# Start-up phase: queue and grouping of the first activation loads, count of warm-up matmuls, and timing of the first RMS statistic task

A Trainium2 kernel in Tile, reviewed for correctness before it was run.

## The reference

~~~python
import math
import jax
import jax.numpy as jnp
from jax import lax
import numpy as np
D_MODEL = 2048
BATCH = 1
SEQ = 256
DEPTH = 1
NSA_HEADS = 8
NSA_KV_GROUPS = 2
NSA_HPG = NSA_HEADS // NSA_KV_GROUPS
NSA_HEAD_DIM = 128
NSA_WIDTH = NSA_HEADS * NSA_HEAD_DIM
NSA_KV_WIDTH = NSA_KV_GROUPS * NSA_HEAD_DIM
CMP_BLOCK = 32
CMP_STRIDE = 16
CMP_HIDDEN = 256
SEL_BLOCK = 64
SEL_TOP_N = 16
SEL_FORCE = 1000.0
WINDOW = 512
NSA_QBLOCK = 32
GDN_HEADS = 8
GDN_HEAD_DIM = 128
GDN_WIDTH = GDN_HEADS * GDN_HEAD_DIM
CONV_WIDTH = 4
GDN_CHUNK = 64
REL_BUCKETS = 32
REL_MAX_DIST = 128
D_FF = 4 * D_MODEL
NORM_EPS = 1e-6
IN_SPLIT_SIZES = (NSA_WIDTH, 6 * NSA_KV_WIDTH, 3 * NSA_HEADS, 3 * GDN_WIDTH, GDN_WIDTH, GDN_HEADS, GDN_HEADS, 2 * D_MODEL)
IN_COLS = NSA_WIDTH + 6 * NSA_KV_WIDTH + 3 * NSA_HEADS + 3 * GDN_WIDTH + GDN_WIDTH + GDN_HEADS + GDN_HEADS + 2 * D_MODEL
kernel_name = 'hybrid_nsa_gdn_block'
def rms_norm(x, w):
    xf = x.astype(jnp.float32)
    y = xf * lax.rsqrt(jnp.mean(xf * xf, axis=-1, keepdims=True) + NORM_EPS)
    return (y * w.astype(jnp.float32)).astype(x.dtype)
def masked_softmax(s, valid):
    s = jnp.where(valid, s.astype(jnp.float32), -jnp.inf)
    m = jnp.max(s, axis=-1, keepdims=True)
    m = jnp.where(jnp.isfinite(m), m, 0.0)
    e = jnp.exp(s - m)
    return e / jnp.maximum(jnp.sum(e, axis=-1, keepdims=True), 1e-30)
def t5_bucket(dist):
    n = jnp.maximum(dist, 0)
    exact = REL_BUCKETS // 2
    nf = jnp.maximum(n, 1).astype(jnp.float32)
    large = exact + (jnp.log(nf / exact) / math.log(REL_MAX_DIST / exact) * (REL_BUCKETS - exact)).astype(jnp.int32)
    large = jnp.minimum(large, REL_BUCKETS - 1)
    return jnp.where(n < exact, n, large)
def rel_bias_grid(rel_table, dist):
    tq, tk = dist.shape
    b = rel_table[t5_bucket(dist)]
    return b.reshape(tq, tk, NSA_KV_GROUPS, NSA_HPG).transpose(2, 3, 0, 1)
def compress_tokens(kv, pe, w1, w2):
    b, s, g, dh = kv.shape
    n_sub = CMP_BLOCK // CMP_STRIDE
    n_cmp = s // CMP_STRIDE - n_sub + 1
    r = kv.reshape(b, s // CMP_STRIDE, CMP_STRIDE, g, dh)
    blocks = jnp.concatenate([r[:, j:j + n_cmp] for j in range(n_sub)], axis=2)
    blocks = blocks + pe[None, None, :, None, :]
    flat = blocks.transpose(0, 1, 3, 2, 4).reshape(b, n_cmp, g, CMP_BLOCK * dh)
    return jax.nn.gelu(flat @ w1) @ w2
def nsa_attention(q, kv, gate_logits, rel_table, pe_k, pe_v, w1_k, w2_k, w1_v, w2_v):
    b, s, _ = q.shape
    g_, j_, dh = NSA_KV_GROUPS, NSA_HPG, NSA_HEAD_DIM
    scale = dh ** -0.5
    q = q.reshape(b, s, g_, j_, dh)
    k_c, v_c, k_s, v_s, k_w, v_w = [t.reshape(b, s, g_, dh) for t in jnp.split(kv, 6, axis=-1)]
    kc = compress_tokens(k_c, pe_k, w1_k, w2_k)
    vc = compress_tokens(v_c, pe_v, w1_v, w2_v)
    n_cmp = kc.shape[1]
    n_sel = s // SEL_BLOCK
    top_n = min(SEL_TOP_N, n_sel)
    ks = k_s.reshape(b, n_sel, SEL_BLOCK, g_, dh).transpose(0, 3, 1, 2, 4)
    vs = v_s.reshape(b, n_sel, SEL_BLOCK, g_, dh).transpose(0, 3, 1, 2, 4)
    pad = ((0, 0), (WINDOW, 0), (0, 0), (0, 0))
    kw = jnp.pad(k_w, pad)
    vw = jnp.pad(v_w, pad)
    gates = jax.nn.sigmoid(gate_logits).reshape(b, s, g_, j_, 3)
    cmp_end = jnp.arange(n_cmp) * CMP_STRIDE + (CMP_BLOCK - 1)
    c_start = np.arange(n_cmp) * CMP_STRIDE
    s_start = np.arange(n_sel) * SEL_BLOCK
    cover = jnp.asarray(((c_start[:, None] <= s_start[None, :] + SEL_BLOCK - 1)
                         & (c_start[:, None] + CMP_BLOCK - 1 >= s_start[None, :])).astype(np.float32))
    sel_ids = jnp.arange(n_sel)
    rel_flat = rel_table.reshape(REL_BUCKETS, g_, j_).transpose(1, 0, 2).reshape(g_ * REL_BUCKETS, j_)
    group_off = jnp.arange(g_)[None, :, None, None, None] * REL_BUCKETS
    gather_blocks = jax.vmap(jax.vmap(lambda blk, ix: blk[ix]))
    def query_block(i):
        q0 = i * NSA_QBLOCK
        t = q0 + jnp.arange(NSA_QBLOCK)
        qb = lax.dynamic_slice_in_dim(q, q0, NSA_QBLOCK, axis=1)
        gb = lax.dynamic_slice_in_dim(gates, q0, NSA_QBLOCK, axis=1)
        dist_c = t[:, None] - cmp_end[None, :]
        s_c = jnp.einsum('btgjd,bngd->bgjtn', qb, kc) * scale + rel_bias_grid(rel_table, dist_c)
        p_c = masked_softmax(s_c, dist_c >= 0)
        o_c = jnp.einsum('bgjtn,bngd->btgjd', p_c.astype(vc.dtype), vc)
        imp = jnp.einsum('bgjtn,nm->btgm', p_c, cover)
        cur = t // SEL_BLOCK
        forced = (sel_ids[None, :] == 0) | (sel_ids[None, :] == cur[:, None]) | (sel_ids[None, :] == cur[:, None] - 1)
        causal_blk = sel_ids[None, :] <= cur[:, None]
        score = jnp.where(causal_blk[:, None, :], imp + jnp.where(forced, SEL_FORCE, 0.0)[:, None, :], -jnp.inf)
        top_val, top_idx = lax.top_k(score, top_n)
        top_idx = top_idx.transpose(0, 2, 1, 3)
        k_sel = gather_blocks(ks, top_idx)
        v_sel = gather_blocks(vs, top_idx)
        key_pos = top_idx[..., None] * SEL_BLOCK + jnp.arange(SEL_BLOCK)
        dist_s = t[None, None, :, None, None] - key_pos
        valid_s = jnp.isfinite(top_val).transpose(0, 2, 1, 3)[..., None] & (dist_s >= 0)
        bias_s = rel_flat[group_off + t5_bucket(dist_s)]
        s_s = jnp.einsum('btgjd,bgtnrd->bgjtnr', qb, k_sel) * scale + jnp.moveaxis(bias_s, -1, 2)
        n_keys = top_n * SEL_BLOCK
        p_s = masked_softmax(s_s.reshape(b, g_, j_, NSA_QBLOCK, n_keys),
                             valid_s.reshape(b, g_, 1, NSA_QBLOCK, n_keys))
        o_s = jnp.einsum('bgjtnr,bgtnrd->btgjd', p_s.reshape(s_s.shape).astype(v_sel.dtype), v_sel)
        kwb = lax.dynamic_slice_in_dim(kw, q0, WINDOW + NSA_QBLOCK, axis=1)
        vwb = lax.dynamic_slice_in_dim(vw, q0, WINDOW + NSA_QBLOCK, axis=1)
        kpos = q0 - WINDOW + jnp.arange(WINDOW + NSA_QBLOCK)
        dist_w = t[:, None] - kpos[None, :]
        valid_w = (dist_w >= 0) & (dist_w < WINDOW) & (kpos[None, :] >= 0)
        s_w = jnp.einsum('btgjd,bsgd->bgjts', qb, kwb) * scale + rel_bias_grid(rel_table, dist_w)
        p_w = masked_softmax(s_w, valid_w)
        o_w = jnp.einsum('bgjts,bsgd->btgjd', p_w.astype(vwb.dtype), vwb)
        return gb[..., 0:1] * o_c + gb[..., 1:2] * o_s + gb[..., 2:3] * o_w
    out = lax.map(query_block, jnp.arange(s // NSA_QBLOCK))
    return out.transpose(1, 0, 2, 3, 4, 5).reshape(b, s, NSA_WIDTH)
def causal_depthwise_conv(x, w):
    return lax.conv_general_dilated(x, w[:, None, :], window_strides=(1,), padding=[(CONV_WIDTH - 1, 0)],
                                    dimension_numbers=('NWC', 'WIO', 'NWC'), feature_group_count=x.shape[-1])
def l2_normalize(x):
    return x * lax.rsqrt(jnp.sum(x * x, axis=-1, keepdims=True) + NORM_EPS)
def gated_delta_rule(q, k, v, g, beta):
    b, s, h, dk = q.shape
    dv = v.shape[-1]
    c = GDN_CHUNK
    n = s // c
    q = l2_normalize(q) * dk ** -0.5
    k = l2_normalize(k)
    def chunks(t):
        return jnp.moveaxis(t.reshape(b, n, c, h, *t.shape[3:]), 3, 1)
    q, k, v, g, beta = (chunks(t) for t in (q, k, v, g, beta))
    g = jnp.cumsum(g, axis=-1)
    kb = k * beta[..., None]
    vb = v * beta[..., None]
    tri = jnp.tril(jnp.ones((c, c), dtype=bool))
    strict = jnp.tril(jnp.ones((c, c), dtype=bool), -1)
    diff = g[..., :, None] - g[..., None, :]
    decay = jnp.where(tri, jnp.exp(jnp.where(tri, diff, 0.0)), 0.0)
    lower = jnp.where(strict, jnp.einsum('bhncd,bhnsd->bhncs', kb, k) * decay, 0.0)
    eye = jnp.eye(c, dtype=q.dtype)
    tinv = lax.linalg.triangular_solve(eye + lower, jnp.broadcast_to(eye, lower.shape),
                                       left_side=True, lower=True, unit_diagonal=True)
    u = tinv @ vb
    w = tinv @ (kb * jnp.exp(g)[..., None])
    qk = jnp.einsum('bhncd,bhnsd->bhncs', q, k) * decay
    def step(state, inp):
        qn, kn, un, wn, gn, qkn = inp
        v_new = un - wn @ state
        o = (qn * jnp.exp(gn)[..., None]) @ state + qkn @ v_new
        g_last = gn[..., -1:]
        state = state * jnp.exp(g_last)[..., None] + jnp.einsum('bhck,bhcv->bhkv', kn * jnp.exp(g_last - gn)[..., None], v_new)
        return state, o
    xs = tuple(jnp.moveaxis(t, 2, 0) for t in (q, k, u, w, g, qk))
    state0 = jnp.zeros((b, h, dk, dv), q.dtype)
    _, o = lax.scan(step, state0, xs)
    return o.transpose(1, 0, 3, 2, 4).reshape(b, s, h, dv)
def gated_deltanet(qkv, z, a, bl, conv_w, a_log, dt_bias, norm_w):
    b, s, _ = qkv.shape
    dtype = qkv.dtype
    qkv = jax.nn.silu(causal_depthwise_conv(qkv, conv_w)).astype(jnp.float32)
    q, k, v = jnp.split(qkv, 3, axis=-1)
    shape = (b, s, GDN_HEADS, GDN_HEAD_DIM)
    beta = jax.nn.sigmoid(bl.astype(jnp.float32))
    g = -jnp.exp(a_log.astype(jnp.float32)) * jax.nn.softplus(a.astype(jnp.float32) + dt_bias.astype(jnp.float32))
    o = gated_delta_rule(q.reshape(shape), k.reshape(shape), v.reshape(shape), g, beta)
    o = o * lax.rsqrt(jnp.mean(o * o, axis=-1, keepdims=True) + NORM_EPS) * norm_w.astype(jnp.float32)
    o = o * jax.nn.silu(z.astype(jnp.float32)).reshape(shape)
    return o.reshape(b, s, GDN_WIDTH).astype(dtype)
def hybrid_layer(x, rel_table, ln1_w, w_in, pe_k, pe_v, w1_k, w2_k, w1_v, w2_v, conv_w, a_log, dt_bias,
                 gdn_norm_w, w_pa, w_pb, w_o, ln2_w, w_up, w_down):
    h = rms_norm(x, ln1_w)
    proj = h @ w_in
    offs = [int(o) for o in np.cumsum(IN_SPLIT_SIZES)[:-1]]
    nsa_q, nsa_kv, nsa_gate, gdn_qkv, gdn_z, gdn_a, gdn_b, merge = jnp.split(proj, offs, axis=-1)
    o_a = nsa_attention(nsa_q, nsa_kv, nsa_gate, rel_table, pe_k, pe_v, w1_k, w2_k, w1_v, w2_v)
    o_b = gated_deltanet(gdn_qkv, gdn_z, gdn_a, gdn_b, conv_w, a_log, dt_bias, gdn_norm_w)
    g_a, g_b = jnp.split(jax.nn.sigmoid(merge), 2, axis=-1)
    x = x + (g_a * (o_a @ w_pa) + g_b * (o_b @ w_pb)) @ w_o
    h = rms_norm(x, ln2_w)
    return x + jnp.square(jax.nn.relu(h @ w_up)) @ w_down
def setup_inputs(seed: int = 0) -> dict:
    key = jax.random.key(seed)
    k = jax.random.split(key, 21)
    f32 = jnp.float32
    L = DEPTH
    def normal(kk, shape, scale):
        return jax.random.normal(kk, shape, f32) * scale
    cmp_in = CMP_BLOCK * NSA_HEAD_DIM
    dt = jnp.exp(jax.random.uniform(k[12], (L, GDN_HEADS), f32, math.log(1e-3), math.log(1e-1)))
    return {
        'x': normal(k[0], (BATCH, SEQ, D_MODEL), 1.0),
        'rel_table': normal(k[1], (REL_BUCKETS, NSA_HEADS), 0.5),
        'ln1_w': 1.0 + normal(k[2], (L, D_MODEL), 0.02),
        'w_in': normal(k[3], (L, D_MODEL, IN_COLS), D_MODEL ** -0.5),
        'cmp_pe_k': normal(k[4], (L, CMP_BLOCK, NSA_HEAD_DIM), 0.1),
        'cmp_pe_v': normal(k[5], (L, CMP_BLOCK, NSA_HEAD_DIM), 0.1),
        'cmp_w1_k': normal(k[6], (L, cmp_in, CMP_HIDDEN), cmp_in ** -0.5),
        'cmp_w2_k': normal(k[7], (L, CMP_HIDDEN, NSA_HEAD_DIM), CMP_HIDDEN ** -0.5),
        'cmp_w1_v': normal(k[8], (L, cmp_in, CMP_HIDDEN), cmp_in ** -0.5),
        'cmp_w2_v': normal(k[9], (L, CMP_HIDDEN, NSA_HEAD_DIM), CMP_HIDDEN ** -0.5),
        'conv_w': normal(k[10], (L, CONV_WIDTH, 3 * GDN_WIDTH), CONV_WIDTH ** -0.5),
        'a_log': jnp.log(jax.random.uniform(k[11], (L, GDN_HEADS), f32, 1.0, 16.0)),
        'dt_bias': dt + jnp.log(-jnp.expm1(-dt)),
        'gdn_norm_w': 1.0 + normal(k[13], (L, GDN_HEAD_DIM), 0.02),
        'w_pa': normal(k[14], (L, NSA_WIDTH, D_MODEL), NSA_WIDTH ** -0.5),
        'w_pb': normal(k[15], (L, GDN_WIDTH, D_MODEL), GDN_WIDTH ** -0.5),
        'w_o': normal(k[16], (L, D_MODEL, D_MODEL), D_MODEL ** -0.5),
        'ln2_w': 1.0 + normal(k[17], (L, D_MODEL), 0.02),
        'w_up': normal(k[18], (L, D_MODEL, D_FF), D_MODEL ** -0.5),
        'w_down': normal(k[19], (L, D_FF, D_MODEL), D_FF ** -0.5),
        'ln_f_w': 1.0 + normal(k[20], (D_MODEL,), 0.02),
    }
def reference(x, rel_table, ln1_w, w_in, cmp_pe_k, cmp_pe_v, cmp_w1_k, cmp_w2_k, cmp_w1_v, cmp_w2_v, conv_w,
              a_log, dt_bias, gdn_norm_w, w_pa, w_pb, w_o, ln2_w, w_up, w_down, ln_f_w):
    for l in range(DEPTH):
        x = hybrid_layer(x, rel_table, ln1_w[l], w_in[l], cmp_pe_k[l], cmp_pe_v[l], cmp_w1_k[l], cmp_w2_k[l],
                         cmp_w1_v[l], cmp_w2_v[l], conv_w[l], a_log[l], dt_bias[l], gdn_norm_w[l],
                         w_pa[l], w_pb[l], w_o[l], ln2_w[l], w_up[l], w_down[l])
    return rms_norm(x, ln_f_w)
_drawn_inputs = setup_inputs
def setup_inputs(seed=0):
    import zlib
    import numpy as np
    out = dict(_drawn_inputs(seed))
    spreads = {}
    factors = {'ln1_w': 4.618,
     'cmp_pe_k': 23.29,
     'cmp_pe_v': 28.456,
     'gdn_norm_w': 8.0,
     'ln2_w': 12.946,
     'ln_f_w': 8.258,
     'rel_table': 3.308}
    for name, (base, spread) in spreads.items():
        noise = np.random.default_rng([zlib.crc32(name.encode()), seed]).standard_normal(out[name].shape)
        drawn = base * np.exp(spread * noise) if base else spread * noise
        out[name] = jnp.asarray(drawn.astype(out[name].dtype))
    for name, factor in factors.items():
        out[name] = (out[name] * factor).astype(out[name].dtype)
    return out
~~~

## The kernel before

This version passed the check below.

Parts that the change does not touch are left out, as marked.

~~~python
import math
from contextlib import ExitStack
import numpy as np
import concourse.bass as bass
import concourse.tile as tile
from concourse import mybir
import concourse._compat as _compat
def _warn_once_fixed(msg, *args, **kwargs):
    kwargs.pop("level", None)
_compat.warn_once_per_call_stack = _warn_once_fixed
_compat.log.warn_once_per_call_stack = _warn_once_fixed
F32 = mybir.dt.float32
FR = mybir.dt.float32r
BF = mybir.dt.bfloat16
AF = mybir.ActivationFunctionType
OP = mybir.AluOpType
AX = mybir.AxisListType
T = 256
D = 2048
KD = D // 128
H = 8
HD = 128
EPS = 1e-6
NEG = -1e30
NCMP = 15
LOOK = 6
NRAW = 6
VEC_LN, VEC_CONV, VEC_NORM, VEC_ADT, VEC_PE, VEC_W2 = 0, 48, 144, 145, 161, 225
NVEC = 737
SCALE = HD ** -0.5
class Unit:
    def __init__(self, src, gemm, evac=None, cols=2048, prep=None):
        self.src, self.gemm, self.evac, self.cols, self.prep = src, gemm, evac or {}, cols, prep
def build(tc, xt, lnv, vecs, rel, onehot, win, wsm, wc, wpab, wo, wup, wdn, out):
    nc = tc.nc
    ctx = ExitStack()
    V, S, G, PE = nc.vector, nc.scalar, nc.gpsimd, nc.tensor
    cst = ctx.enter_context(tc.tile_pool(name="cst", bufs=1))
    dram = ctx.enter_context(tc.tile_pool(name="dr", bufs=1, space=bass.MemoryType.DRAM))
    stream = ctx.enter_context(tc.tile_pool(name="stream", bufs=1))
    tmp = ctx.enter_context(tc.tile_pool(name="tmp", bufs=1))
    hold = ctx.enter_context(tc.tile_pool(name="hold", bufs=1))
    psum = ctx.enter_context(tc.tile_pool(name="psum", bufs=1, space=bass.MemoryType.PSUM))
    ctx.enter_context(tc.manual_schedule())
    def sideps(name="sp"):
        return psum.tile([128, 512], F32, name=name, tag="side", bufs=4)
    def gps(name="gp"):
        return psum.tile([128, 512], F32, name=name, tag="gemm", bufs=3)
    def act(o, i, f, **kw):
        return S.activation(o, i, f, **kw)
    raws = {}
    units = []
    blocks = []
    def load(u, q, n=2):
        un = units[u]
        w = un.cols // 4
        if q % 2 == 0:
            raws[u, q // 2] = stream.tile([128, 2 * w], F32, name="raw", tag="raw", bufs=NRAW)
        o = (q % 2) * w
        nc.sync.dma_start(out=raws[u, q // 2][:, o:o + n * w], in_=un.src[:, q * w:(q + n) * w])
    whs, wls = {}, {}
    def split(b):
        u, q = blocks[b]
        w = units[u].cols // 4
        raw = raws[u, q // 2]
        if units[u].prep:
            whs[b], wls[b] = raw, None
            return
        raw = raw[:, (q % 2) * w:(q % 2) * w + w]
        wt = stream.tile([128, 2 * w], FR, name="wt", tag="wt", bufs=LOOK + 1)
        c = 40 if units[u] is sm else w
        r, p = raw.rearrange("p (k c) -> p k c", c=c), wt.rearrange("p (k a c) -> p k a c", a=2, c=c)
        whs[b], wls[b] = (wt, None) if c < w else (wt[:, :w], wt[:, w:])
        if c < w:
            act(p[:, :, 0], r, AF.Copy)
            V.tensor_tensor(p[:, :, 1], r, p[:, :, 0].bitcast(F32), op=OP.subtract)
            return
        wh, wl = whs[b], wls[b]
        n = 2 if b == 0 else 1
        for i in range(n):
            c = slice(i * w // n, (i + 1) * w // n)
            act(wh[:, c], raw[:, c], AF.Copy)
            V.tensor_tensor(wl[:, c], raw[:, c], wh[:, c].bitcast(F32), op=OP.subtract)
            if b == 0:
                x_split(2 * i, 2)
    lnt = cst.tile([128, 3, KD], F32, name="lnt")
    nc.scalar.dma_start(out=lnt, in_=lnv)
    pool_a2 = tc.alloc_tile_pool(name="pa2", bufs=1)
    pool_x0 = tc.alloc_tile_pool(name="px0", bufs=1)
    xT = pool_x0.tile([128, KD, T], F32, name="xT")
    ln1, ln2, lnf = lnt[:, 0], lnt[:, 1], lnt[:, 2]
    xs = hold.tile([128, KD, 2 * T], FR, name="xs", tag="xs")
    vec = cst.tile([128, NVEC], F32, name="vec")
    ident = cst.tile([128, 128], F32, name="ident")
    identb = cst.tile([128, 128], BF, name="identb")
    ones = cst.tile([128, 128], F32, name="ones")
    tri = cst.tile([128, 128], F32, name="tri")
    strict = cst.tile([128, 128], F32, name="strict")
    maskneg = cst.tile([128, 128], BF, name="maskneg")
    ams = [[cst.tile([128, 2, 32 << lev], F32, name=f"am{i}{lev}") for lev in range(2)] for i in range(2)]
    bmask = cst.tile([128, 4, 32], F32, name="bmask")
    sq = cst.tile([128, 128], F32, name="sq")
    id32 = cst.tile([128, 32], F32, name="id32")
    half = cst.tile([128, 2], F32, name="half")
    mhalf = cst.tile([128, 2], F32, name="mhalf")
    pcs = [cst.tile([128, 2, 128], F32, name=f"pc{i}") for i in range(2)]
    kall = cst.tile([128, 2, 527], F32, name="kall")
    vall = cst.tile([128, 2, 2, 2, 128], F32, name="vall")
    vcp = cst.tile([128, 2, 128], F32, name="vcp")
    tabl = cst.tile([33, 8], F32, name="tabl")
    zs = cst.tile([128, T], F32, name="zs")
    R = cst.tile([128, T], F32, name="R")
    sqs = cst.tile([128, T], F32, name="sqs")
    gb = cst.tile([128, 2, 40], F32, name="gb")
    gg = cst.tile([128, 2, 8], F32, name="gg")
    eG = cst.tile([128, 8], F32, name="eG")
    neG = cst.tile([128, 8], F32, name="neG")
    eR = cst.tile([128, 8], F32, name="eR")
    tvec = dram.tile([8, 512], F32, name="tvec")
    tskew = dram.tile([128, 8, 512], F32, name="tskew")
    ldr = [[dram.tile([4, 16, 2, w], F32, name=f"ldr{i}{w}") for w in (32, 16)] for i in range(3)]
    G.memset(half, 0.5)
    def consts_pool():
        G.memset(ones, 1.0)
        G.memset(zs, 0.0)
        G.memset(mhalf, -0.5)
        warm(5)
        G.affine_select(ident, ones, pattern=[[1, 128]], compare_op=OP.is_equal, fill=0.0, base=0,
                        channel_multiplier=-1)
        G.affine_select(tri, ones, pattern=[[1, 128]], compare_op=OP.is_ge, fill=0.0, base=0,
                        channel_multiplier=-1)
        G.affine_select(strict, ones, pattern=[[-1, 128]], compare_op=OP.is_gt, fill=0.0, base=0,
                        channel_multiplier=1)
        G.affine_select(maskneg, zs[:, :128], pattern=[[1, 128]], compare_op=OP.is_ge, fill=NEG, base=0,
                        channel_multiplier=-1)
        G.tensor_copy(identb, ident)
        for i in range(2):
            for lev in range(2):
                G.memset(ams[i][lev], 0.0)
        G.memset(bmask, 0.0)
        for b in range(4):
            G.memset(bmask[32 * b:32 * b + 32, b, :], 1.0)
        G.tensor_tensor(id32, ident[:, 0:32], ident[:, 32:64], op=OP.add)
        for b in range(2, 4):
            G.tensor_tensor(id32, id32, ident[:, 32 * b:32 * b + 32], op=OP.add)
        for p in pcs:
            G.memset(p, 0.0)
    def warm(n):
        w = sideps("warm")
        for i in range(n):
            PE.matmul(w[:, :T], zs[:, :128], zs, start=(i == 0), stop=(i == n - 1))
    def row_sum(ps, sq, first, last):
        for c in range(2):
            PE.matmul(ps[c][:, :128], sq[:, c * 128:(c + 1) * 128], ones, start=first, stop=last)
    def row_pow(ps, power):
        col = tmp.tile([128, 2], F32, name="rc", tag="rc", bufs=2)
        for c in range(2):
            V.tensor_scalar(col[:, c:c + 1], ps[c][:, 0:1], 1.0 / D, EPS, op0=OP.mult, op1=OP.add)
        if power == -0.5:
            G.tensor_tensor(col, col, mhalf, op=OP.pow)
            yield
        else:
            V.reciprocal(col, col)
        dg = tmp.tile([128, 2, 128], F32, name="dg", tag="dg", bufs=1)
        for c in range(2):
            V.tensor_scalar(dg[:, c], ident, col[:, c:c + 1], None, op0=OP.mult)
        yield
        bc = sideps()
        PE.matmul(bc[:, :T], ones, dg.rearrange("p c t -> p (c t)"), start=True, stop=True)
        return bc
    def row_stat(sq, dst, power):
        ps = [sideps() for _ in range(2)]
        row_sum(ps, sq, True, True)
        bc = yield from row_pow(ps, power)
        act(dst, bc[:, :T], AF.Copy)
    tasks = []
    def spawn(gen):
        tasks.append(gen)
    def start(gen):
        tasks.append(gen)
        advance(gen)
    def advance(g):
        try:
            next(g)
        except StopIteration:
            tasks.remove(g)
    def wait(n):
        for _ in range(n):
            yield
    def step_tasks():
        cnt["step"] += 1
        for g in list(tasks):
            advance(g)
    def mm3(ps, wh, wl, rhs, M, first, last):
        for j, r in enumerate(rhs):
            PE.matmul(ps[:M, :], wh[:, j * M:(j + 1) * M], r, start=(first and j == 0), stop=False)
        for j, r in enumerate(rhs):
            PE.matmul(ps[:M, :T], wl[:, j * M:(j + 1) * M], r[:, :T], start=False, stop=(last and j == 3))
    def mm3n(ps, wh, wl, rhs, M, first, last):
        for j, r in enumerate(rhs):
            w = wh[:, j * M:(j + 1) * M]
            PE.matmul(ps[:M, :T], w, r[:, :T], start=(first and j == 0), stop=False)
            PE.matmul(ps[:M, :T], w, r[:, T:], start=False, stop=False)
            PE.matmul(ps[:M, :T], wl[:, j * M:(j + 1) * M], r[:, :T], start=False, stop=(last and j == 3))
    def dense(rhs, M=128, nq=4, tag=None, mm=mm3):
        st = {}
        def gemm(q, wh, wl):
            if q % nq == 0:
                st["ps"] = gps() if tag is None else psum.tile([128, 512], F32, name="gp", tag=tag, bufs=4 if tag == "side" else 1)
            mm(st["ps"], wh, wl, [rhs(4 * q + j) for j in range(4)], M, q % nq == 0, q % nq == nq - 1)
            return st["ps"]
        return gemm
    def small_gemm():
        st = {}
        def gemm(q, wh, wl):
            if q == 0:
                st["ps"] = sideps()
            for j in range(4):
                k = 4 * q + j
                PE.matmul(st["ps"][:80, :], wh[:, 80 * j:80 * j + 80], xs[:, k, :], start=(k == 0), stop=(k == 15))
            return st["ps"]
        return gemm
    def xsr(k):
        return xs[:, k, :]
    def psum_add(ps, M=128):
        a = tmp.tile([128, T], F32, name="a", tag="a", bufs=2)
        act(a[:M], ps[:M, T:2 * T], AF.Copy)
        t = tmp.tile([128, T], F32, name="t", tag="t", bufs=2)
        V.tensor_tensor(t[:M], ps[:M, :T], a[:M], op=OP.add)
        return t
    pools = {}
    PG1 = {0: 8, .5: 7, .25: 3, 1: 15, 2: 4}
    PG2 = {0: 4, 1: 4, 1.5: 2, 2: 5, 3: 2, 4: 2}
    def page(shape, dt=F32, name="pg", kb=1):
        return pools["a1"].tile(shape, dt, name=name, tag=f"g{int(4 * kb)}", bufs=PG1[kb])
    def pagea(shape, dt=F32, name="pg", kb=1):
        return pool_a2.tile(shape, dt, name=name, tag=f"a{int(2 * kb)}", bufs=PG2[kb])
    osp = {}
    raws_o = {}
    def head_raw(i):
        if i not in raws_o:
            raws_o[i] = hold.tile([128, 2, T], F32, name="oraw", tag=f"o{i}")
        return raws_o[i]
    def head_out(i):
        osp[i] = hold.tile([128, 2 * T], FR, name="osp", tag=f"o{i}")
        return osp[i]
    th = {}
    pp = {}
    gk, gv, gz, kc = {}, {}, {}, {}
    cnt = {"pc": 0, "at": 0, "step": 0, "last": -9, "lb": 0, "pool": 0, "heads": 0}
    done = set()
    def ev_gdn(h, which):
# ... lines 253 to 293 left out
    def small(s):
        yield from wait(2)
        ps = sideps()
        for c in range(2):
# ... lines 298 to 328 left out
        V.tensor_tensor(gg, ln, nal.rearrange("p (o h) -> p o h", o=1).to_broadcast([128, 2, 8]), op=OP.mult)
        yield from wait(6)
        ps = sideps()
        PE.matmul(ps[:, 0:8], tri, gg[:, 1, :], start=True, stop=True)
# ... lines 333 to 337 left out
    def gdn(h):
# ... lines 339 to 345 left out
        for c in range(2):
            V.tensor_scalar(e1[:, c], strict, gg[:, c, h:h + 1], None, op0=OP.mult)
        yield from wait(2)
        pT = sideps("pT")
        for i in range(4):
# ... lines 351 to 355 left out
        V.tensor_copy(kn, pT[:, 0:128])
        yield from wait(2)
        V.tensor_scalar(ss[:, 4:8], ss[:, 0:4], EPS, None, op0=OP.add)
        V.reciprocal(ss[:, 10:12], ss[:, 4:6])
# ... lines 360 to 387 left out
        for c in range(2):
            act(vs[:, c], pV[:, c * 128:(c + 1) * 128], AF.Copy, scale=ss[:, 8 + c:9 + c])
        yield from wait(2)
        for b in range(4):
            for i, w in enumerate((32, 16)):
                o = 32 * b + 16 * i
                nc.sync.dma_start(out=ld[i][b], in_=lq[o:o + 16, :, 0, o:o + w])
        yield from wait(3)
        while cnt["lb"] >= 2:
            yield
        cnt["lb"] += 1
        lbs = [pagea([128, 16, 2, 32], name="lb", kb=4), pagea([128, 16, 2, 16], name="lc", kb=2)]
        for lb, l, w in zip(lbs, ld, (32, 16)):
            for b in range(4):
                nc.sync.dma_start(out=lb[32 * b:32 * b + 32].rearrange("p j c w -> p (j c w)"),
                                  in_=bass.AP(tensor=l.tensor, offset=l[b].offset,
                                              ap=[[0, 32], [1, 32 * w]]))
        yield from wait(6)
        while cnt["pool"]:
            yield
# ... lines 408 to 419 left out
        cnt["pool"] = 0
        yield from wait(4)
        xt_ = page([128, 2, 128], name="xt")
        for c in range(2):
            V.tensor_tensor(xt_[:, c].rearrange("p (b w) -> p b w", b=4),
                            tb[:, c:c + 1, :].to_broadcast([128, 4, 32]), bmask, op=OP.mult)
        yield from wait(3 if h < 7 else 2)
        xm = page([128, 2, 128], name="xm")
        for lev in range(2):
# ... lines 429 to 433 left out
            act(flat(xm), pX[:, :256], AF.Copy)
            yield from wait(2 if h < 7 or lev == 0 else 1)
            pA = sideps("pA")
            for c in range(2):
# ... lines 438 to 440 left out
            for a in lo:
                act(flat(am)[a + w:a + 2 * w], pA[a + w:a + 2 * w, :2 * w], AF.Copy, scale=-1.0)
            yield from wait(2 if h < 7 or lev == 0 else 1)
            pB = sideps("pB")
            for c in range(2):
# ... lines 446 to 448 left out
            for a in lo:
                V.tensor_copy(xt_[a:a + w, :, a + w:a + 2 * w],
                              pB[a:a + w, :2 * w].rearrange("p (c t) -> p c t", c=2))
            yield from wait(2 if h < 7 or lev == 0 else 1)
        if h < 7:
            yield
# ... lines 455 to 457 left out
        V.tensor_copy(v0, pv[:, :128])
        yield from wait(2)
        po = sideps("po0")
        PE.matmul(po[:, 0:128], kn, v0, start=True, stop=True)
# ... lines 462 to 465 left out
        act(oo[:, 0], po[:, 128:256], AF.Copy)
        yield from wait(2)
        pq = sideps("pq")
        for a in range(2):
# ... lines 470 to 472 left out
        act(oo[:, 1], pq[:, 128:256], AF.Copy, scale=eG[:, h:h + 1])
        yield from wait(2)
        pv = sideps("pv1")
        PE.matmul(pv[:, :128], xt_[:, 1], vs[:, 1], start=True, stop=True)
        v1 = page([128, 128], name="v1", kb=.5)
        act(v1, pv[:, :128], AF.Copy)
        yield from wait(2 if h < 7 else 1)
        po = sideps("po1")
        PE.matmul(po[:, :128], lq[:, 1, 1], v1, start=True, stop=True)
# ... lines 482 to 489 left out
        for c in range(2):
            act(oo[:, c], oo[:, c], AF.Copy, scale=ss[:, 2 + c:3 + c])
        yield from wait(2)
        while h not in gz:
            yield
# ... lines 495 to 551 left out
    def cmp_gemm(kind, u):
        def gemm(q, wh, wl):
            if u == 0 and q == 0:
                cst_["ps"] = psum.tile([128, 512], F32, name="cps", tag="cmp", bufs=1)
# ... lines 556 to 562 left out
    def ev_cmp(kind):
        def ev(ps):
            hc = pagea([128, T], name="hc")
            act(hc, ps[:, :T], AF.Copy)
            yield from wait(2)
            p = sideps("pcs")
            for i in range(2):
# ... lines 570 to 584 left out
            if kind == 0:
                V.tensor_scalar(y, y, 0.5, None, op0=OP.mult)
                yield from wait(2)
                p = sideps("pkc")
                for i in range(2):
# ... lines 590 to 602 left out
    def bias_table():
        while ("gdn", 0) not in done:
            yield
        G.memset(tabl[32:33, :], NEG)
        nc.sync.dma_start(out=tabl[:32, :], in_=rel)
        oh = pagea([33, 512], name="oh", kb=2)
        nc.sync.dma_start(out=oh, in_=onehot)
        yield from wait(4)
        p = sideps("pbt")
        PE.matmul(p[:8, :], tabl, oh, start=True, stop=True)
        tv = pagea([8, 512], name="tv", kb=2)
        V.tensor_copy(tv, p[:8, :])
        yield from wait(2)
        nc.sync.dma_start(out=tvec, in_=tv)
        yield from wait(4)
        for i in range(8):
            big = pagea([128, 512], name="big", kb=3)
            nc.sync.dma_start(out=big, in_=bass.AP(tensor=tvec.tensor, offset=tvec.offset + i * 512,
                                                   ap=[[0, 128], [1, 512]]))
            yield from wait(6)
            nc.sync.dma_start(out=tskew[:, i, :], in_=big)
            yield from wait(2)
        done.add("bias")
    def ev_q(h):
# ... lines 627 to 634 left out
    def attn(h, q):
# ... lines 636 to 642 left out
        tb = pagea([128, 384], name="tb", kb=1.5)
        nc.sync.dma_start(out=tb, in_=bass.AP(tensor=tskew.tensor, offset=tskew.offset + h * 512 + 127,
                                              ap=[[8 * 512 - 1, 128], [1, 384]]))
        yield
# ... lines 647 to 678 left out
        for i, v in enumerate(views):
            V.tensor_scalar(v, v, mx[:, i:i + 1], None, op0=OP.mult)
            if i == 2:
                yield
        yield from wait(4)
        pt = pagea([128, 2, 512], name="pt", kb=4)
        for w in range(2):
# ... lines 686 to 691 left out
            else:
                act(pt[:, w], p, AF.Copy)
                yield
        yield from wait(3)
        po = sideps("pAo")
        PE.matmul(po[:, :T], vcp[:, g], pt[:, :, 384:512], start=True, stop=False)
# ... lines 698 to 705 left out
    def ev_merge(br, dm):
        def ev(ps):
# ... lines 708 to 710 left out
            if "th" in pp:
                x = pp["th"].tile([128, T], F32, name="th", tag="th", bufs=16)
            else:
                x = cst.tile([128, T], F32, name=f"th{br}{dm}")
# ... lines 715 to 734 left out
    def ev_wo(dm):
        def ev(ps):
            a = tmp.tile([128, T], F32, name="a", tag="a", bufs=2)
# ... lines 738 to 747 left out
            else:
                q = tmp.tile([128, T], F32, name="q2", tag="q2", bufs=2)
# ... lines 750 to 754 left out
    def stat2():
        yield
        yield from row_stat(sqs, R, -1)
    def ev_up(f):
        def ev(ps):
            t = psum_add(ps)
            V.scalar_tensor_tensor(t, t, 0.0, t, op0=OP.max, op1=OP.mult)
            yield
            hh = mt["h"][f]
            act(hh[:, :T], t, AF.Copy)
            V.tensor_tensor(hh[:, T:], t, hh[:, :T].bitcast(F32), op=OP.subtract)
        return ev
    def dn_units(f, dm):
        st = {}
        def gemm(j):
            def g(q, wh, wl):
                if j == 0 and q == 0:
                    st["ps"] = gps()
                (mm3n if f == 1 and dm == KD - 1 else mm3)(
                    st["ps"], wh, wl, [mt["h"][16 * j + 4 * q + i] for i in range(4)], 128, j == 0 and q == 0,
                    j == 1 and q == 3)
                return st["ps"]
            return g
        u = 32 * f + 2 * dm
        return [Unit(wdn[u], gemm(0)), Unit(wdn[u + 1], gemm(1), {3: ev_dn(f, dm)})]
    def ev_dn(f, dm):
        def ev(ps):
            last = f == 1 and dm == KD - 1
            if last:
                t = tmp.tile([128, T], F32, name="t", tag="t", bufs=2)
                V.tensor_tensor(t, ps[:, :T], R, op=OP.mult)
            else:
                t = psum_add(ps)
                V.tensor_tensor(t, t, R, op=OP.mult)
            x2 = mt["x"][:, dm, :]
            V.tensor_tensor(x2, x2, t, op=OP.add)
            if last:
                q = tmp.tile([128, T], F32, name="q2", tag="q2", bufs=2)
                V.tensor_tensor(q, x2, x2, op=OP.mult)
                act(x2, x2, AF.Copy, scale=lnf[:, dm:dm + 1])
                warm(3)
                row_sum(mt["ps"], q, False, True)
                warm(3)
                return
            yield
            if f == 1:
                if dm == 0:
                    G.tensor_tensor(sqs, x2, x2, op=OP.mult)
                else:
                    q = tmp.tile([128, T], F32, name="q2", tag="q2", bufs=2)
                    G.tensor_tensor(q, x2, x2, op=OP.mult)
                    G.tensor_tensor(sqs, sqs, q, op=OP.add)
                yield
                act(x2, x2, AF.Copy, scale=lnf[:, dm:dm + 1])
                if dm == KD - 2:
                    yield
                    mt["ps"] = [sideps() for _ in range(2)]
                    row_sum(mt["ps"], sqs, True, False)
        return ev
    WQ, WKV, WG, WZ, WM = 0, 8, 20, 44, 52
    def U(i, ev):
        return Unit(win[i], dense(xsr, mm=mm3n), {3: ev})
    def gu(h, which):
        return U(WG + which * 8 + h, ev_gdn(h, which))
    zu = [U(WZ + h, ev_z(h)) for h in range(H)]
    sm = Unit(wsm, small_gemm(), {3: ev_small}, cols=640)
    kcu = [U(WKV + g, ev_c(0, g)) for g in range(2)]
    vcu = [U(WKV + 2 + g, ev_c(1, g)) for g in range(2)]
    ksu = {(g, w): U(WKV + 4 + 4 * w + g, ev_k(g, w)) for g in range(2) for w in range(2)}
    vsu = {(g, w): U(WKV + 6 + 4 * w + g, ev_v(g, w)) for g in range(2) for w in range(2)}
    qu = [U(WQ + h, ev_q(h)) for h in range(H)]
    cu = {(k, u): Unit(wc[4 * k + u], cmp_gemm(k, u), {3: ev_cmp(k)} if u == 3 else None, prep=cmp_prep(k, u))
          for k in range(2) for u in range(4)}
    mu = [[Unit(win[WM + 16 * br + dm], dense(xsr), {3: ev_merge(br, dm)}) for br in range(2)] for dm in range(KD)]
    pu = [Unit(wpab[dm], dense(lambda k: osp[k], nq=2), {1: ev_pab(dm, 0), 3: ev_pab(dm, 1)})
          for dm in range(KD)]
    g3 = [[gu(h, 1), gu(h, 0), gu(h, 2)] for h in range(H)]
    seq = []
    seq += g3[0] + [sm, kcu[0], kcu[1], vcu[0]]
    for h, side in enumerate([[vcu[1], zu[0]], [ksu[0, 0], zu[1]], [vsu[0, 0], zu[2]], [zu[3]], [zu[4]],
                              [zu[5]], []], 1):
        for i in range(3):
            seq += [g3[h][i]] + side[i:i + 1]
    seq += [ksu[0, 1], vsu[0, 1], ksu[1, 0], cu[0, 0], ksu[1, 1], cu[0, 1], vsu[1, 0], cu[0, 2], vsu[1, 1], cu[0, 3]]
    seq += [zu[6], zu[7], cu[1, 0], qu[0], cu[1, 1], qu[1], cu[1, 2], qu[2], cu[1, 3]] + qu[3:]
    seq += mu[0]
    nM = len(seq)
    NPRE = 8
    for dm in range(1, NPRE):
        seq += mu[dm]
    nA = len(seq)
    for dm in range(KD):
        seq.append(pu[dm])
        if dm + NPRE < KD:
            seq += mu[dm + NPRE]
    nB = len(seq)
    for dm in range(KD):
        seq.append(Unit(wo[dm], dense(lambda k: mt["m"][:, k, :]), {3: ev_wo(dm)}))
    for f in range(2):
        for t in range(32):
            seq.append(Unit(wup[32 * f + t], dense(lambda k: mt["xs2"][:, k, :]), {3: ev_up(t)}))
        for dm in range(KD):
            seq += dn_units(f, dm)
    units.extend(seq)
    NI = 4
    blocks += [(u, q) for q in range(4) for u in range(NI)]
    u = NI
    while u < len(units):
        n = 2 if units[u].prep else 1
        blocks += [(u + j, q) for q in range(4) for j in range(n)]
        u += n
    units[2].gemm = dense(xsr, tag="cmp", mm=mm3n)
    def x_split(k, n):
        for k in range(k, k + n):
            act(xs[:, k, :T], xT[:, k, :], AF.Copy, scale=ln1[:, k:k + 1])
            V.scalar_tensor_tensor(xs[:, k, T:], xT[:, k, :], ln1[:, k:k + 1], xs[:, k, :T].bitcast(F32),
                                   op0=OP.mult, op1=OP.subtract)
    def x_square(c):
        x4 = xT[:, 4 * c:4 * c + 4, :]
        act(x4, x4, AF.Square)
    def x_fold(a, n, o):
        V.tensor_tensor(xT[:, a - o:a - o + n, :], xT[:, a - o:a - o + n, :], xT[:, a:a + n, :], op=OP.add)
    def x_sum():
        x_fold(2, 2, 2)
        V.tensor_tensor(sqs, xT[:, 0], xT[:, 1], op=OP.add)
    def x_load(k, n):
        nc.sync.dma_start(out=xT[:, k:k + n, :], in_=xt[:, k:k + n, :])
    raws[0, 0] = stream.tile([128, 1024], F32, name="raw", tag="raw", bufs=NRAW)
    smraw = pool_x0.tile([128, 640], F32, name="smraw")
    nc.sync.dma_start(out=raws[0, 0][:, 0:256], in_=units[0].src[:, 0:256])
    x_load(0, 1)
    x_load(1, 1)
    nc.sync.dma_start(out=raws[0, 0][:, 256:512], in_=units[0].src[:, 256:512])
    x_load(2, 2)
    for c in range(4):
        for u in range(3):
            if u + c:
                load(u, c, 1)
            if u == 0 and c:
                x_load(4 * c, 4)
        if c == 0:
            nc.sync.dma_start(out=smraw, in_=wsm)
            raws[3, 0], raws[3, 1] = smraw[:, :320], smraw[:, 320:]
    nc.sync.dma_start(out=vec, in_=vecs)
    consts_pool()
    sqat = {5: [(x_square, 0)], 9: [(x_square, 1)], 12: [(x_fold, 4, 4, 4)], 13: [(x_square, 2)],
            17: [(x_square, 3), (x_fold, 8, 4, 8)], 18: [(x_fold, 12, 4, 12)], 19: [(x_sum,)]}
    def split_at(b):
        if b >= len(blocks):
            return
        split(b)
        if 0 < b < 4 * NI and b % NI == 0:
            x_split(4 * (b // NI), 4)
        for f, *args in sqat.get(b, ()):
            f(*args)
    act(eG[:, 0:2], half, AF.Tanh)
    for b in range(LOOK):
        split_at(b)
    def stat1():
        V.tensor_scalar(vec[:, VEC_CONV:VEC_CONV + 96], vec[:, VEC_CONV:VEC_CONV + 96], 0.5, None, op0=OP.mult)
        yield from row_stat(sqs, R, -0.5)
        spawn(bias_table())
        done.add("R")
    pend = []
    pool_b = None
    clock = 0.0
    loaded = 0
    halves = [(u, q) for u, q in blocks if q % 2 == 0]
    at = {x: b for b, x in enumerate(blocks)}
    lastq = [at[u, q + 1] + (LOOK if units[u].prep else 0) for u, q in halves if units[u] is not sm]
    halves = [x for x in halves if x[0] >= NI]
    for b, (u, q) in enumerate(blocks):
        if b == 4 * nM + 1:
            while not all(("gdn", h) in done for h in range(H)):
                step_tasks()
            pools["a1"].release()
            pp["th"] = tc.alloc_tile_pool(name="thp", bufs=1, side="right")
        if b == 4 * nA:
            while tasks:
                step_tasks()
            pool_a2.release()
            pool_b = tc.alloc_tile_pool(name="pb", bufs=1)
            mt["m"] = pool_b.tile([128, KD, 2 * T], FR, name="m", tag="m32")
        if b == 4 * nB:
            mt["xs2"] = hold.tile([128, KD, 2 * T], FR, name="xs2", tag="xs")
        if b == 4 * (nB + 16):
            hB = pool_b.tile([128, KD, 2 * T], FR, name="hB", tag="m32")
            mt["h"] = [hold.tile([128, 2 * T], FR, name="hA", tag=f"o{k}") for k in range(KD)]
            mt["h"] += [hB[:, k, :] for k in range(KD)]
        while loaded < len(halves) and lastq[max(0, loaded + 6 - NRAW)] < b + LOOK:
            load(*halves[loaded])
            loaded += 1
        if "R" in done:
            for f, ps in pend:
                start(f(ps))
            pend = []
        if b == 4 * nB:
            pp["th"].release()
            pool_x = tc.alloc_tile_pool(name="px", bufs=1, side="right")
            mt["x"] = pool_x.tile([128, KD, T], F32, name="x2")
            for c in range(4):
                nc.gpsimd.dma_start(out=mt["x"][:, 4 * c:4 * c + 4, :], in_=xt[:, 4 * c:4 * c + 4, :])
        split_at(b + LOOK)
        for n in (12, 20):
            if b + n < len(blocks):
                un = units[blocks[b + n][0]]
                if un.prep and blocks[b + n][1] == 0 and (un is cu[0, 0]) == (n == 20):
                    spawn(un.prep())
        un = units[u]
        ps = un.gemm(q, whs.pop(b), wls.pop(b))
        if b == 4 * NI:
            pool_x0.release()
            pools["a1"] = tc.alloc_tile_pool(name="pa1", bufs=1)
            spawn(stat1())
        if q in un.evac:
            pend.append((un.evac[q], ps))
        clock += 0.44 if un.prep else 1.3
        if clock >= 1.2:
            clock = 0.0
            step_tasks()
    for f, ps in pend:
        start(f(ps))
    while tasks:
        step_tasks()
    g = row_pow(mt["ps"], -0.5)
    while True:
        try:
            next(g)
        except StopIteration as e:
            bc = e.value
            break
    x2 = mt["x"]
    for i, (a, n) in enumerate(((0, 1), (1, 2), (3, 2), (5, 3), (8, 4), (12, 4))):
        V.tensor_tensor(x2[:, a:a + n, :], x2[:, a:a + n, :],
                        bc[:, :T].rearrange("p (o t) -> p o t", o=1).to_broadcast([128, n, T]), op=OP.mult)
        (nc.scalar if i % 2 else nc.sync).dma_start(out=out[:, a:a + n, :], in_=x2[:, a:a + n, :])
    pool_x.release()
    pool_b.release()
    ctx.close()
def _bucket_onehot():
    d = 255 - np.arange(512)
    n = np.maximum(d, 0)
    nf = np.maximum(n, 1).astype(np.float32)
    large = 16 + (np.log(nf / np.float32(16)) / np.float32(math.log(8)) * np.float32(16)).astype(np.int32)
    large = np.minimum(large, 31)
    b = np.where(n < 16, n, large)
    oh = np.zeros((33, 512), np.float32)
    oh[b[d >= 0], np.nonzero(d >= 0)[0]] = 1.0
    oh[32, d < 0] = 1.0
    return oh
def _units(w):
    k, n = w.shape
    return np.ascontiguousarray(w.reshape(k // 128, 128, n // 128, 128).transpose(2, 1, 0, 3)).reshape(
        n // 128, 128, k)
def _layout(inp):
    f = {k: np.asarray(v) for k, v in inp.items()}
    w_in = f["w_in"][0]
    a = {}
    a["xt"] = np.ascontiguousarray(f["x"][0].T.reshape(KD, 128, T).transpose(1, 0, 2))
    ln = np.stack([f["ln1_w"][0], f["ln2_w"][0], f["ln_f_w"]])
    a["lnv"] = np.ascontiguousarray(ln.reshape(3, KD, 128).transpose(2, 0, 1))
    v = np.zeros((128, NVEC), np.float32)
    v[:, VEC_CONV:VEC_CONV + 96] = f["conv_w"][0].reshape(4, 24, 128).transpose(2, 1, 0).reshape(128, 96)
    v[:, VEC_NORM] = f["gdn_norm_w"][0]
    v[:, VEC_ADT:VEC_ADT + 8] = f["a_log"][0][None]
    v[:, VEC_ADT + 8:VEC_ADT + 16] = f["dt_bias"][0][None]
    for i, s in enumerate("kv"):
        v[:, VEC_PE + 32 * i:VEC_PE + 32 * i + 32] = f["cmp_pe_" + s][0].T
        v[:, VEC_W2 + 256 * i:VEC_W2 + 256 * i + 256] = \
            f["cmp_w2_" + s][0].reshape(2, 128, 128).transpose(1, 0, 2).reshape(128, 256)
    a["vecs"] = v
    a["rel"] = np.ascontiguousarray(f["rel_table"])
    a["onehot"] = _bucket_onehot()
    big = np.concatenate([w_in[:, 0:2560], w_in[:, 2584:6680], w_in[:, 6696:10792]], axis=1)
    a["win"] = _units(big)
    s = np.concatenate([w_in[:, 2560:2584], w_in[:, 6680:6696]], axis=1)
    a["wsm"] = np.ascontiguousarray(s.reshape(KD, 128, 40).transpose(1, 0, 2)).reshape(128, 640)
    a["wc"] = np.concatenate([
        np.ascontiguousarray(f["cmp_w1_" + s][0].reshape(4, 8, 128, 256).transpose(0, 2, 1, 3)).reshape(4, 128, 2048)
        for s in "kv"])
    a["wpab"] = _units(np.concatenate([f["w_pa"][0], f["w_pb"][0]], axis=0))
    a["wo"] = _units(f["w_o"][0])
    a["wup"] = _units(f["w_up"][0])
    wd = _units(f["w_down"][0])
    a["wdn"] = np.ascontiguousarray(wd.reshape(KD, 128, 2, 2, 2048).transpose(2, 0, 3, 1, 4)).reshape(64, 128, 2048)
    return a
_NAMES = ["xt", "lnv", "vecs", "rel", "onehot", "win", "wsm", "wc", "wpab", "wo", "wup", "wdn"]
def kernel(**inputs):
# ... lines 1043 to 1046 left out
    args = [nc.dram_tensor(f"in_{n}_dram", arrays[n].shape, mybir.dt.from_np(arrays[n].dtype),
                           kind="ExternalInput").ap() for n in _NAMES]
    args.append(nc.dram_tensor("out_dram", (128, KD, T), F32, kind="ExternalOutput").ap())
# ... lines 1050 to 1055 left out
~~~

## The change

The change shortens the start of the kernel. The first four slices of `xT` arrive as two two-slice loads on the scalar engine's DMA queue, so that they are issued beside the weight loads on sync, and one warm-up matmul is dropped. The `stat1` task waits two task steps before its row sums, so that the tensor engine reaches them only after the vector engine has finished folding the squares into `sqs`, and keeps streaming weight matmuls meanwhile.

~~~diff
--- before.py
+++ after.py
@@ -123,9 +123,9 @@
     def consts_pool():
         G.memset(ones, 1.0)
         G.memset(zs, 0.0)
         G.memset(mhalf, -0.5)
-        warm(5)
+        warm(4)
         G.affine_select(ident, ones, pattern=[[1, 128]], compare_op=OP.is_equal, fill=0.0, base=0,
                         channel_multiplier=-1)
         G.affine_select(tri, ones, pattern=[[1, 128]], compare_op=OP.is_ge, fill=0.0, base=0,
                         channel_multiplier=-1)
@@ -876,17 +876,16 @@
         V.tensor_tensor(xT[:, a - o:a - o + n, :], xT[:, a - o:a - o + n, :], xT[:, a:a + n, :], op=OP.add)
     def x_sum():
         x_fold(2, 2, 2)
         V.tensor_tensor(sqs, xT[:, 0], xT[:, 1], op=OP.add)
-    def x_load(k, n):
-        nc.sync.dma_start(out=xT[:, k:k + n, :], in_=xt[:, k:k + n, :])
+    def x_load(k, n, q=nc.sync):
+        q.dma_start(out=xT[:, k:k + n, :], in_=xt[:, k:k + n, :])
     raws[0, 0] = stream.tile([128, 1024], F32, name="raw", tag="raw", bufs=NRAW)
     smraw = pool_x0.tile([128, 640], F32, name="smraw")
     nc.sync.dma_start(out=raws[0, 0][:, 0:256], in_=units[0].src[:, 0:256])
-    x_load(0, 1)
-    x_load(1, 1)
+    x_load(0, 2, nc.scalar)
     nc.sync.dma_start(out=raws[0, 0][:, 256:512], in_=units[0].src[:, 256:512])
-    x_load(2, 2)
+    x_load(2, 2, nc.scalar)
     for c in range(4):
         for u in range(3):
             if u + c:
                 load(u, c, 1)
@@ -911,8 +910,9 @@
     for b in range(LOOK):
         split_at(b)
     def stat1():
         V.tensor_scalar(vec[:, VEC_CONV:VEC_CONV + 96], vec[:, VEC_CONV:VEC_CONV + 96], 0.5, None, op0=OP.mult)
+        yield from wait(2)
         yield from row_stat(sqs, R, -0.5)
         spawn(bias_table())
         done.add("R")
     pend = []
~~~

## The check

The check is the build for the chip, then a run in the instruction-level simulator with its race detector on. The run must end, and the outputs must be finite and agree with the reference within bounds. The ways it can end:

A. it passes
B. a data race: two accesses to the same memory (SBUF, PSUM or DRAM) that nothing orders, a PSUM bank conflict among them
C. a semaphore race: a wait that different increments can meet, or an increment or clear that is not ordered with a wait and can change what the wait sees
D. deadlock or hang: instructions wait on each other for ever, whether the build finds the cycle, the simulator stops, or the run times out
E. NaN or inf turns up in an output or on the way
F. wrong values: finite, but they differ from the reference by more than the check allows
G. a read of memory that was never written or still holds another tile's data, or an access out of bounds
H. the build refuses the kernel: no space, an operand or instruction that the hardware rules do not allow, or a check of the builder such as low-precision accumulation
I. the chip stops the program with an error

## The review, before the run

**Loads of x.** `x_load(0, 2, nc.scalar)` and `x_load(2, 2, nc.scalar)` fill `xT[:, 0:4]`, the same bytes as before. The default `q=nc.sync` keeps the later `x_load(4 * c, 4)` calls unchanged. Their first readers are in `x_split`, and Tile orders reader after load through the tile dependency. Both loads are emitted before any ACT compute, so nothing on ACT can block their issue. Safe.

**Warm-up.** `warm(4)` still sets `start` at i == 0 and `stop` at i == n - 1, and nothing reads the result. Safe.

**Values.** `sqs` is complete after `x_sum`, emitted by `split_at(19)` at b = 13. A later `row_sum` reads the same data. `vec` scaling is unchanged. Numerics are the same.

**Side banks.** At the statistic, live side tiles are the small GEMM's accumulator, two row sums and `bc`. That makes four, with `bufs=4`. This fits.

**GEMM banks against the delayed statistic.** This is the place that deserves the least trust. PSUM is fully allotted: four side, three gemm and one cmp tile, each a whole bank, make eight. No evacuation is emitted before `if "R" in done:` holds, so the delay decides how long the accumulators stay occupied.

The first four units are interleaved over blocks 0–15:
- Units 0 and 1 each take a `gemm` slot.
- Unit 2 uses `cmp`, through `units[2].gemm = dense(xsr, tag="cmp", mm=mm3n)`.
- Unit 3 uses a side bank.

Unit 4 (`kcu[0]`, blocks 16–19) takes the third `gemm` slot at b = 16. Unit 5 (`kcu[1]`, blocks 20–23) calls `gps()` at b = 20 and needs a fourth, with `bufs=3`. Unit 0's accumulator must have been evacuated by then.

`stat1` is spawned at b = 16, ahead of that trip's `step_tasks()`. Each of these blocks adds 1.3 to `clock`, so there is exactly one step per block. `row_pow` with power -0.5 yields twice.
- Before: advances at b = 16, 17 and 18. R is done at the end of b = 18. `pend` starts at the top of b = 19, ahead of unit 5.
- After: two more yields, so advances at b = 16, 17, 18, 19 and 20. R is done at the end of b = 20, after `un.gemm` has run for block 20. `pend` starts at b = 21.

So the code emits unit 5's first matmul into a fourth `gemm` tile while units 0, 1 and 4 still hold all three slots. The readers that would free unit 0 come one block later. One extra step could have fitted, because `pend` is started before the GEMM in the same trip. Two cannot.

Under `tc.manual_schedule()` the written order should be kept on each engine, and the cycle then closes:
- Unit 5's matmul on PE waits for the release of unit 0's tile.
- That release waits for the evacuation instructions, which presumably need R, written by `act(dst, bc[:, :T], AF.Copy)` on ACT.
- That copy waits for the `bc` matmul, which stands on PE behind unit 5's matmuls of block 20.

`sm` offers no escape, since its evacuation is also in `pend`. Only a scheduler free to move the `bc` matmul ahead of the blocked one would get out. The hand-placed waits throughout suggest that the written order is what executes.

**Other tasks.** `bias_table` also starts two steps later but waits for `("gdn", 0)` anyway. The release of `pool_x0` at b = 16 follows all emitted readers of `xT` and `smraw`. Both are fine.

A slot wait of this kind should be reported at build time as a deadlock. A less likely outcome is that slots rotate and the late evacuation reads a tile already replaced.

Chances: A 7%, B 1%, C 1%, D 84%, E 0.5%, F 1%, G 3%, H 2%, I 0.5%.

Forecast: D

## The result

The version deadlocked.

~~~text
DeadlockException: Deadlock detected!
Tile gp_555 (needed by I-556, InstMatmult from kernel.py::202) is waiting for a slot of tag 'gemm' of pool 'psum' (bufs=3); all of that tag's slots are held by gp_224, gp_242, gp_474.
Tile raw_606 (needed by I-607, InstDMACopy from kernel.py::60) is waiting for a slot of tag 'raw' (without tag= or offset=, a tile's tag is its name) of pool 'stream' (bufs=6); all of that tag's slots are held by raw_369, raw_410, raw_445, raw_469, raw_507, raw_550.
If the tiles on a line above must be live at the same time, raise bufs= for their tag or give some of them another tag.
  line 1050, in kernel: with tile.TileContext(nc) as tc:
~~~

## The repair

A later version passed the same check. Against the failing version:

~~~diff
--- before.py
+++ after.py
@@ -905,19 +905,19 @@
         if 0 < b < 4 * NI and b % NI == 0:
             x_split(4 * (b // NI), 4)
         for f, *args in sqat.get(b, ()):
             f(*args)
     act(eG[:, 0:2], half, AF.Tanh)
     for b in range(LOOK):
         split_at(b)
     def stat1():
         V.tensor_scalar(vec[:, VEC_CONV:VEC_CONV + 96], vec[:, VEC_CONV:VEC_CONV + 96], 0.5, None, op0=OP.mult)
-        yield from wait(2)
+        yield
         yield from row_stat(sqs, R, -0.5)
         spawn(bias_table())
         done.add("R")
     pend = []
     pool_b = None
     clock = 0.0
     loaded = 0
     halves = [(u, q) for u, q in blocks if q % 2 == 0]
     at = {x: b for b, x in enumerate(blocks)}
~~~

## Why

**The fault.** `yield from wait(2)` in `stat1` delays the end of the statistic by two task steps. Every evacuation is held back by `if "R" in done:`. Two steps carry the first evacuations past the point where a fourth `gemm` tile is needed.

**Slots.** The first 16 blocks interleave units 0 to 3.
- Unit 0 takes a `gemm` slot at b = 0 and unit 1 takes one at b = 1.
- Unit 2 uses tag `cmp`, and unit 3 uses a side tile.
- Unit 4 owns blocks 16–19 and takes the third slot at b = 16.
- Unit 5 owns blocks 20–23 and calls `gps()` at b = 20.

`gps` has `bufs=3`, so unit 0, 1 or 4 must give up a slot before unit 5 can start. In the message these three are gp_224, gp_242 and gp_474, and the waiter is gp_555.

**Steps.** Each of these blocks adds 1.3 to `clock`, so `step_tasks()` runs once per trip, after `un.gemm`. `stat1` is spawned at b = 16, before that trip's step. `row_pow` with power -0.5 yields twice.
- Passing version: advances at b = 16, 17, 18. `pend` starts at the top of b = 19.
- Failing version: advances at b = 16 to 20. `done.add("R")` comes at the end of b = 20, and `pend` starts at the top of b = 21.

**The cycle, in code order.**
1. The holders' matmuls are emitted from trips 0, 1 and 16.
2. Unit 5's first matmul, the waiter, is emitted in trip 20.
3. Later in trip 20 the step emits the `bc` matmul on PE and `act(dst, bc[:, :T], AF.Copy)` on ACT.
4. In trip 21 the evacuations that read the holders are started.

The waiter needs step 4. Step 4 presumably needs R, which the copy on ACT writes. That copy needs the `bc` matmul, which stands on PE behind the waiter. Under `tc.manual_schedule()` nothing moves `bc` ahead, and the build reports the deadlock.

**The `raw` line of the message.** It follows from the same stall.
- Loading is gated by `lastq[max(0, loaded + 6 - NRAW)] < b + LOOK`. By that gate the first `raw` allocation after gp_555 falls in trip 22.
- It reuses the slot of unit 6's second half, which is last read by the split of block 27.
- That split is emitted in trip 21, behind the stuck copy on ACT. Its `wt` tile also needs the slot of block 20, whose matmuls are the stalled ones.

Six `raw` slots are therefore not too few.

**The repair.** One line changes: `yield from wait(2)` becomes `yield`. The advances are then b = 16 to 19, and R is done at the end of trip 19. `pend` starts at the top of trip 20, before that trip's `un.gemm`. The `bc` matmul and the start of the evacuations now come before unit 5's matmul in the order of emission, so the cycle is gone. This is a cure, but it has no spare trip: one more yield brings the fault back, as the failing run shows.

The `warm(4)` line and the `x_load` calls on `nc.scalar` remain in the repaired version, which passes. They have no part in the fault.

**Not settled.** The bodies of `ev_gdn` (units 0 and 1) and `ev_c` (unit 4) are left out, so it is not shown whether their evacuations read R. If they do, the cycle closes. Raising `bufs` for `gemm`, as the message offers, would need a ninth bank unless another tag gave one up (not run).

## On a chip

The build stops, so no program reaches a chip. The waits themselves are real: the Trainium skill's "TensorE: Matmul & The Clock Gate" says that matmuls stay in program order and only weight loads are pulled ahead, so an instruction stream with these waits would hang there too (not run).

## The review in hindsight

The forecast was right, and for the reason that the tool gives. The deciding step was counting both sides on one clock: which unit asks for the fourth `gemm` tile ("Unit 5 … calls `gps()` at b = 20") and in which trip R is done ("at the end of b = 20, after `un.gemm` has run for block 20").

The review then closed the cycle through the `bc` matmul instead of stopping at full slots, which settled deadlock against a mere stall. Its remark "One extra step could have fitted" is the repair that later passed.

It did not foresee the `raw` line of the message, but that line is a consequence and does not change the cause.

## What to carry to other kernels

When a yield is added to a cooperative task, count in loop trips when the flag it sets becomes true, and compare that with the trip in which the next tile of each full tag is first written. Check the order inside the trip as well: here `pend` starts before the GEMM and tasks step after it, so one yield passes and two deadlock. When a deadlock message names two tags, find which wait comes first in code order, since the other may only be stuck behind it.
